# Convolution, feed-forward, differential attention, feed-forward and final norm over 1024 tokens

A Trainium2 kernel in raw Bass, and a series of changes to it. Each change is traced through the code, then its result is given.

The kernel keeps a 1024 by 1024 activation in SBUF as two halves, `LA` and `LB`, of 512 tokens and runs a convolution block, a feed-forward layer, eight attention heads, a second feed-forward layer and a final norm. The sync engine streams weight blocks into two `raw` stages; the scalar engine copies each block into a high part, the vector engine subtracts to get the low part, and the tensor engine multiplies both parts into PSUM. During attention the gpsimd engine passes or gain-scales each loaded block and halves the `bias` ramp once per head. The five engines are separate instruction streams, and explicit semaphores with running counts such as `w_lo`, `s_ev` and `pj_ev` order every hand-over between them. Counts inside a head are written as a multiple of `h` plus a constant.

## The inputs

The reference program's inputs, by name, type and shape:

~~~text
x: float32 [1, 1024, 1024]
conv_norm_g: float32 [1, 1024]
pw1_w: float32 [1, 1024, 2048]
pw1_b: float32 [1, 2048]
dw_w: float32 [1, 31, 1024]
dw_b: float32 [1, 1024]
conv_ln_g: float32 [1, 1024]
conv_ln_b: float32 [1, 1024]
pw2_w: float32 [1, 1024, 1024]
pw2_b: float32 [1, 1024]
kv_norm_g: float32 [1024]
w_k: float32 [1024, 1024]
w_v: float32 [1024, 1024]
attn_norm_g: float32 [1, 1024]
w_q: float32 [1, 1024, 1024]
lambda_q1: float32 [1, 64]
lambda_k1: float32 [1, 64]
lambda_q2: float32 [1, 64]
lambda_k2: float32 [1, 64]
subln_g: float32 [1, 128]
w_o: float32 [1, 1024, 1024]
ffn_norm_g: float32 [2, 1024]
ffn_w1: float32 [2, 1024, 2816]
ffn_w3: float32 [2, 1024, 2816]
ffn_w2: float32 [2, 2816, 1024]
final_norm_g: float32 [1024]
~~~

## The kernel

This version passes the check below. Parts that the changes do not touch are left out, as marked.

~~~python
import math
from contextlib import ExitStack
from dataclasses import dataclass
import concourse.bass as bass
from concourse import mybir
F32 = mybir.dt.float32
F32R = mybir.dt.float32r
F16 = mybir.dt.float16
ALU = mybir.AluOpType
ACT = mybir.ActivationFunctionType
AX_X = mybir.AxisListType.X
P = 128
D = 1024
T = 1024
HT = 512
KC = D // P
TB = T // P
F = 2816
FC = F // P
CW = 31
PAD = CW - 1
HEADS = 8
HD = 64
EPS = 1e-6
LAMBDA_INIT = 0.8 - 0.6 * math.exp(-0.3)
QK_SCALE = HD ** -0.5
Q_SHIFT = 2.0 ** -9
MASKED = -65504.0
RING = 4
LA, LB = 0, 1
# ... lines 31 to 42 left out
    def nh(self):
        return len(self.halves)
    def first(self, g):
        return sum(self.sizes[:g])
# ... lines 47 to 77 left out
BLOCKS = F1.block0 + F1.blocks()
# ... lines 79 to 91 left out
def square(v, k, hf=0):
    return v * KC + k if v < SUM_F1 else (SUM_F1 + 2 * (v - SUM_F1)) * KC + 2 * k + hf
OP_PW1, OP_LN_A, OP_F0A, OP_LN_B, OP_F0B, OP_ATT, OP_F1 = 0, 2, 3, 4, 5, 6, 8
TAPS0 = 16
CONV_OPS = CW + 1
STEPS = 5
MEAN_LAG = 2
CENTRE_AT, SUM_AT, ROOT_AT, SCALE_AT, SPLIT_AT = 55, 56, 60, 61, 63
ATT_SPLIT_AT, ATT_ROOT_AT = 4, 14
UP_END = F0A.blocks() - KC
VECS = {}
# ... lines 103 to 106 left out
NVEC = sum(r for _, r in VECS.values())
DWR = CW * KC // 2
KB = 1024
X_AT = 0
S_AT = 32 * KB
G_AT = S_AT + 64 * KB
RAW_AT = G_AT + 48 * KB
W_AT = RAW_AT + 8 * KB
RSTD_AT = W_AT + 32 * KB
R_AT = RSTD_AT + 4 * KB
SMALL_AT = R_AT + 18 * KB
UP = PAD + HT
def trunk(nc, a, out):
    with ExitStack() as ctx:
# ... lines 121 to 123 left out
        def sem(name):
            return ctx.enter_context(nc.semaphore(name))
# ... lines 126 to 186 left out
        ps = nc.alloc_psum_tensor("ps", [P, 8, HT], F32)
        def col(name, k=0):
            return vec[:, bass.ds(VECS[name][0] + k, 1)]
        def X(k, hf):
            return xT[:, 4 * hf:4 * hf + 4, k, :]
        def by_block(ap):
            return ap.rearrange("p (a b) -> p a b", b=P)
# ... lines 194 to 252 left out
        osq_ok = sem("osq_ok")
        ov_mm = sem("ov_mm")
        ostd_ok = sem("ostd_ok")
        orec_ok = sem("orec_ok")
        o_ev = sem("o_ev")
        o_hi = sem("o_hi")
        o_lo = sem("o_lo")
        wo_mm = sem("wo_mm")
        wo_ev = sem("wo_ev")
        y_ok = sem("y_ok")
        yt_mm = sem("yt_mm")
        yt_ev = sem("yt_ev")
        stored = sem("stored")
        block = ctx.enter_context(nc.Block())
        def flat(ap):
            return ap.rearrange("p a b -> p (a b)")
        Q_R, K_R, V_R, O_R = range(4)
        SLOT = {Q_R: 0, K_R: 1, V_R: 0, O_R: 3}
        def att_block(h, r):
            return h * 4 + (ATT0 + 3 + r)
        def att_stage(r):
            return (ATT0 + 3 + r) % 2
        def att_landed(h, r):
            return h * 32 + 16 * ((ATT0 + 3 + r) // 2 + 1)
        TR = 14
        FIRST_ORDER = (0, 2, 1, 3, 4, 5)
        TR_AT = [2 + sum(1 + j // 4 for j in range(i)) for i in range(TB)]
        BESIDE = [("w", "w", "w", ""), ("ppp", "ppw", "pppw", ""), ("ppp", "pp", "pwppw", ""),
                  ("ppw", "ppp", "wppp", ""), ("ppw", "pp", "wpp", "pp"), ("pp", "ppw", "pp", "w"),
                  ("pp", "p", "p", "p"), ("pp", "", "wwp", "ppw")]
        EARLY = BESIDE[TB - 1][2].count("w") + BESIDE[TB - 1][3].count("w")
# ... lines 284 to 306 left out
        def _(sp):
            for n, (name, (at0, rows)) in enumerate(VECS.items()):
                src = a[name]
                flat_src = src.rearrange("a (r p) -> (a r) p", p=P) if len(src.shape) == 2 else \
                    src.rearrange("(r p) -> r p", p=P)
                sp.dma_start(vrow[at0:at0 + rows, :], flat_src).then_inc(vec_in, 16)
            sp.dma_start(dwrow[:, :, :], a["dw_w"][0].rearrange("j (c p) -> (j c) p", p=P)
                         .rearrange("(s q) p -> q s p", s=2)).then_inc(vec_in, 16)
            for n, name in enumerate(("lambda_q1", "lambda_k1", "lambda_q2", "lambda_k2")):
                sp.dma_start(lamv[:, n, :], a[name].broadcast_to([P, HD])).then_inc(vec_in, 16)
            xin = a["x"][0].rearrange("(t p) d -> t p d", p=P)
            for t in range(2):
                sp.dma_start(xrow[:, t, :], xin[t]).then_inc(x_in[t], 16)
            def load(b, src):
                if b >= 2:
                    sp.wait_ge(w_lo, b - 1)
                sp.dma_start(raw[b % 2][:, 0:src.shape[1], :], src).then_inc(raw_in[b % 2], 16)
            pw1 = a["pw1_w"][0].rearrange("(k p) n -> p k n", p=P)
            pw2 = a["pw2_w"][0].rearrange("(k p) n -> p k n", p=P)
            def cols(w, n):
                return w[:, :, n * P:(n + 1) * P]
            for n in range(KC):
                load(gate_block(n), cols(pw1, KC + n))
                load(gate_block(n) + 1, cols(pw1, n))
                if n == 0:
                    for t in range(2, TB):
                        sp.dma_start(xrow[:, t, :], xin[t]).then_inc(x_in[t], 16)
            def ffn(f):
                u1 = w1[f.layer].rearrange("(k p) n -> p k n", p=P)
                u3 = w3[f.layer].rearrange("(k p) n -> p k n", p=P)
                u2 = w2[f.layer].rearrange("(k p) n -> p k n", p=P)
                for g, what, c, b in f.order():
                    c0 = f.first(g)
                    if what == "w2":
                        load(b, u2[:, c0:c0 + f.sizes[g], c * P:(c + 1) * P])
                    else:
                        load(b, cols(u1 if what == "w1" else u3, c0 + c))
# ... lines 344 to 352 left out
            def att_load(h, r, src):
                st = raw[att_stage(r)]
                sp.wait_ge(w_lo, att_block(h, r) - 1)
                sp.dma_start(st[:, :, :] if len(src.shape) == 3 else flat(st), src).then_inc(raw_in[att_stage(r)], 16)
            def qkv_cols(w, h):
                return w[:, :, bass.ds(h * P, P)]
            wo = a["w_o"][0]
            for b, w in enumerate((wq, wk, wv)):
                att_load(0, b - 3, qkv_cols(w, 0))
            def head_blocks(h):
                for r, w in ((Q_R, wq), (K_R, wk), (V_R, wv)):
                    att_load(h, r, qkv_cols(w, h + 1))
                att_load(h, O_R, wo[bass.ds(h * P, P), :])
            for h in range(HEADS - 1):
                head_blocks(h)
            att_load(HEADS - 1, 0, wo[(HEADS - 1) * P:HEADS * P, :])
            ffn(F1)
            for t in range(TB):
                sp.wait_ge(yt_ev, t + 1)
                sp.dma_start(out[0, t * P:(t + 1) * P, :], yout[:, t, :]).then_inc(stored, 16)
            sp.wait_ge(stored, 16 * TB)
        @block.gpsimd
        def _(pool):
            pool.memset(ident[:, :], 0.0).then_inc(consts, 1)
            pool.memset(ones[:, :], 1.0).then_inc(consts, 1)
            pool.memset(eps, EPS).then_inc(consts, 1)
            pool.wait_ge(consts, 1)
            pool.affine_select(out=ident[:, :], in_=ident[:, :], compare_op=ALU.not_equal, fill=1.0, base=0,
                               pattern=[[-1, P]], channel_multiplier=1).then_inc(consts, 1)
            pool.memset(upA[:, :, 0:PAD], 0.0).then_inc(zero_ok, 1)
            def att_passed(h, r, gain=None):
                pool.wait_ge(raw_in[att_stage(r)], att_landed(h, r))
                if gain is None:
                    pool.sem_inc(raw_ok, 1)
                else:
                    at0 = VECS[gain][0]
                    g = vec[:, at0:at0 + KC].unsqueeze(2).to_broadcast([P, KC, P])
                    rw = raw[att_stage(r)][:, :, :]
                    pool.tensor_tensor(rw, rw, g, ALU.mult).then_inc(raw_ok, 1)
                    pool.wait_ge(raw_ok, att_block(h, r) - ATT0 + 1)
            att_passed(0, -3, "attn_norm_g")
            att_passed(0, -2, "kv_norm_g")
            pool.wait_ge(s_lo, OP_F0B * KC)
            bt = bias[:, :]
            pool.iota(sc1[:, :], pattern=[[1, T]], base=-(T - P), channel_multiplier=-1,
                      allow_small_or_imprecise_dtypes=True).then_inc(bias_ok, 1)
            pool.wait_ge(bias_ok, 1)
            pool.tensor_scalar(bt, sc1[:, :], Q_SHIFT / QK_SCALE, 0.0, ALU.mult, ALU.add).then_inc(bias_ok, 1)
            def head_bias(h):
                pool.wait_ge(s_ev, h * (2 * TB) + 2)
                pool.wait_ge(bias_ok, 2 * h + 2)
                pool.tensor_scalar(bt, bt, 0.5, 0.0, ALU.mult, ALU.add).then_inc(bias_ok, 1)
                pool.wait_ge(bias_ok, 2 * h + 3)
                pool.affine_select(out=bias[:, T - P:T], in_=bias[:, T - P:T], compare_op=ALU.is_ge, fill=MASKED,
                                   base=0, pattern=[[-1, P]], channel_multiplier=1).then_inc(bias_ok, 1)
            att_passed(0, -1, "kv_norm_g")
            def head_pool(h):
                att_passed(h, Q_R, "attn_norm_g")
                head_bias(h)
                att_passed(h, K_R, "kv_norm_g")
                att_passed(h, V_R, "kv_norm_g")
                att_passed(h, O_R)
            head_bias(0)
            att_passed(0, Q_R, "attn_norm_g")
            att_passed(0, K_R, "kv_norm_g")
            att_passed(0, V_R, "kv_norm_g")
            att_passed(0, O_R)
            for h in range(1, HEADS - 1):
                head_pool(h)
            head_bias(HEADS - 1)
            att_passed(HEADS - 1, 0)
        @block.scalar
        def _(act):
            def squares(i, buf, src, ready, value):
                act.wait_ge(ready, value)
                if i >= 2:
                    act.wait_ge(sum_mm, i - 1)
                act.activation(buf[:, i % 2, :] if len(src.shape) == 2 else by_block(buf[:, i % 2, :]), src,
                               ACT.Square).then_inc(sq_ok, 1)
            def root(n, hf, i, bank=5):
                act.wait_ge(sum_mm, i + 1)
                act.activation(rstd[:, hf, :], ps[:, bank, :], ACT.Sqrt, bias=eps, scale=1.0 / D).then_inc(std_ok, 1)
            def hi(b):
                if b >= BLOCKS:
                    return
                s = b % RING
                n = down_size(b)
                if ATT0 <= b < F1.block0:
                    act.wait_ge(raw_ok, b - ATT0 + 1)
                else:
                    act.wait_ge(raw_in[b % 2], 16 * (b // 2 + 1))
                if b >= F1.block0 + RING or RING <= b < F1.block0:
                    act.wait_ge(mm, results_through(b - RING))
                elif b == F1.block0 + 2:
                    act.wait_ge(qk_lo, 2 * HEADS)
                elif b == F1.block0 + 3:
                    act.wait_ge(wo_mm, 16 * HEADS)
                elif b >= F1.block0:
                    act.wait_ge(pj_mm, 6 * HEADS)
                act.activation(flat(Wh[s][:, 0:n, :]), flat(raw[b % 2][:, 0:n, :]), ACT.Copy).then_inc(w_hi, 1)
            act.wait_ge(consts, 4)
            for t in range(TB):
# ... lines 455 to 459 left out
                if t == 3:
                    hi(0)
                    act.wait_ge(vec_ev, 3)
                    for k in range(KC):
                        act.wait_ge(xn_t, k + 1)
                        act.activation(Sh[:, LA, k, :], ps[:, k, :], ACT.Copy,
                                       scale=col("conv_norm_g", k)).then_inc(s_hi, 1)
                    hi(1)
            for k in range(KC):
                act.wait_ge(xn_t, KC + k + 1)
                act.activation(Sh[:, LB, k, :], ps[:, 4 + k % 4, :], ACT.Copy,
                               scale=col("conv_norm_g", k)).then_inc(s_hi, 1)
            act.wait_ge(lam_s, 2)
            act.activation(lexp, lsum, ACT.Exp).then_inc(lam_e, 1)
            def x_copies(q0):
                for q in range(q0, q0 + 4):
                    act.wait_ge(xr_t, q + 1)
                    act.activation(X(q % KC, q // KC), by_block(ps[:, 4 + q % 4, :]), ACT.Copy).then_inc(xr_ev, 1)
            for n in range(KC):
                for hf in (LA, LB):
                    hi(gate_block(n) + 2 + hf)
                    act.wait_ge(mm, 4 * n + 2 * hf + 1)
                    if n:
                        act.wait_ge(u_ok, 2 * n - 2 + hf + 1)
# ... lines 484 to 487 left out
                act.wait_ge(u_ok, 2 * n + 1)
                act.activation(upB[:, n, 0:PAD], upA[:, n, HT:UP], ACT.Copy).then_inc(pad_ok, 1)
            def mean(hf):
                act.wait_ge(mean_mm, KC * (hf + 1))
                act.activation(mu[:, :], ps[:, 4, :], ACT.Copy, scale=1.0 / D).then_inc(mu_ok, 1)
            def ln_square(hf, n):
                squares(square(SUM_LN_B if hf else SUM_LN_A, n), sq, (cvB if hf else cvA)[:, n, :],
                        xc_ok, KC * hf + n + 1)
            def ln_split(hf, n):
                c = (cvB if hf else cvA)[:, n, :]
                act.wait_ge(ln_t, KC * hf + n + 1)
                act.activation(c, c, ACT.Silu, bias=col("conv_ln_b", n), scale=col("conv_ln_g", n)).then_inc(ln_y, 1)
                act.wait_ge(ln_y, KC * hf + n + 1)
                if hf == LB and n == 0:
                    act.wait_ge(mm, F0A.result0 + UP_END)
                act.activation(Sh[:, LA, n, :], c, ACT.Copy).then_inc(s_hi, 1)
            mean(LA)
            for n in range(KC):
                ln_square(LA, n)
            root(0, LA, square(SUM_LN_A, KC - 1))
            for n in range(KC):
                ln_split(LA, n)
            for n in range(KC):
                hi(PW2A + n + 2)
                squares(square(SUM_F0A, n), sq, X(n, LA), x_ok, n + 1)
            root(1, LA, square(SUM_F0A, KC - 1))
            for n in range(KC):
                act.wait_ge(fx_ok, n + 1)
                act.activation(Sh[:, LA, n, :], tmp[:, n % 4, :], ACT.Copy, scale=col("ffn_norm_g", n)).then_inc(s_hi, 1)
            def ffn(f, beside):
                for i, (g, what, c, b) in enumerate(f.order()):
                    hi(b + 2)
                    beside(i)
                    for j, hf in enumerate(f.halves):
                        h = f.hidden(g, c, j)
                        act_in = tmp1[:, hf, 0, :] if f.nh == 2 else tmp[:, c % 2, :]
                        if what == "w1" and f.scaled:
                            r = f.result(b, j)
                            act.wait_ge(mm, f.result0 + r + 1)
                            if h >= 2:
                                act.wait_ge(g_ok, h - 1)
                            act.activation(act_in, ps[:, r % 4, :], ACT.Silu).then_inc(silu_ok, 1)
                        elif what == "w1":
                            act.wait_ge(t1_ok, f.plain(g, c, j) + 1)
                            act.activation(act_in, act_in, ACT.Silu).then_inc(silu_ok, 1)
                        elif what == "w3":
                            act.wait_ge(g_ok, h + 1)
                            if f.nh == 2:
                                act.activation(G1h[:, hf, c, :], tmp1[:, hf, 1, :], ACT.Copy).then_inc(hid_hi, 1)
                            else:
                                act.activation(G0h[:, c, :], tmp[:, 2 + c % 2, :], ACT.Copy).then_inc(hid_hi, 1)
            def beside_f0a(i):
                if i == CENTRE_AT:
# ... lines 541 to 550 left out
            for n in range(KC):
                hi(PW2B + n + 2)
                act.wait_ge(x_ok, KC + n + 1)
                act.activation(by_block(Sh[:, LB, n, :]), X(n, LB), ACT.Copy,
                               scale=col("ffn_norm_g", n)).then_inc(s_hi, 1)
                squares(square(SUM_F0B, n), sq, X(n, LB), x_ok, KC + n + 1)
            root(3, LB, square(SUM_F0B, KC - 1))
            def att_high(hf, n, f):
                act.wait_ge(add_ok, f.last_added(n, 0) + 1)
                act.activation(by_block(Sh[:, hf, n, :]), X(n, hf), ACT.Copy).then_inc(s_hi, 1)
            def att_square(hf, n, f):
                squares(square(SUM_ATT_A + hf, n), sq, X(n, hf), add_ok, f.last_added(n, 0) + 1)
# ... lines 563 to 571 left out
                if n < 2:
                    att_square(LB, n, F0B)
            for n in range(2, KC):
                att_square(LB, n, F0B)
            root(5, LB, square(SUM_ATT_B, KC - 1))
            def att_split(h, r, used_sem, used, slot=None):
                act.wait_ge(raw_ok, att_block(h, r) - ATT0 + 1)
                act.wait_ge(used_sem, used)
                act.activation(flat(Wh[SLOT[r] if slot is None else slot]), flat(raw[att_stage(r)]),
                               ACT.Copy).then_inc(w_hi, 1)
            def split_qk(h):
                act.wait_ge(pj_ev, h * 6 + 5)
                if h > 0:
                    act.wait_ge(s_mm, h * (2 * TB))
                act.activation(Qh[:, :], qS[:, :], ACT.Copy).then_inc(qk_hi, 1)
                act.activation(Kh[:, :], kS[:, :], ACT.Copy).then_inc(qk_hi, 1)
            def exps(h, i, c):
                w = (i + 1) * P
                act.wait_ge(s_ev, h * (2 * TB) + (2 * i + c + 3))
                v = (sc1[:, 0:w] if c else sc0[:, i % 2, 0:w])
                m = 2 * (i % 2) + c
                act.activation(v, v, ACT.Exp, bias=negmax[:, m:m + 1], scale=-1.0,
                               accum_out=rowsum[:, m:m + 1]).then_inc(e_ok, 1)
            def v_split(h, n):
                act.wait_ge(tr_mm, h * TR + (n + 1))
                act.activation(flat(Vh[:, 4 * n:4 * n + 4, :]), ps[:, 6, :], ACT.Copy).then_inc(tr_hi, 1)
            def weights_split(h, i, n):
                j0 = 4 * n
                nj = min(4, i + 1 - j0)
                act.wait_ge(tr_mm, h * TR + (TR_AT[i] + n + 1))
                act.activation(ATh[:, j0:j0 + nj, (i % 2) * P:(i % 2 + 1) * P],
                               ps[:, 6, 0:nj * P].rearrange("p (j q) -> p j q", q=P), ACT.Copy).then_inc(tr_hi, 1)
            def out_square(h, hf):
                act.wait_ge(pv_mm, h * 4 + (2 * hf + 2))
                act.activation(ob, ps[:, 7, :], ACT.Square).then_inc(osq_ok, 1)
            def out_root(h, hf):
                act.wait_ge(ov_mm, h * 2 + (hf + 1))
                act.activation(rb, ps[:, 1, :], ACT.Sqrt, bias=eps, scale=1.0 / P).then_inc(ostd_ok, 1)
            def out_hi(h, hf):
                act.wait_ge(o_ev, h * 2 + (hf + 2))
                act.activation(Oh[:, hf * HT:(hf + 1) * HT], ob, ACT.Copy, scale=sub_g).then_inc(o_hi, 1)
            def head(h, first=False, last=False):
                for i in range(TB):
                    more = i + 1 < TB
                    if i == 1 and not first:
                        out_root(h - 1, 1)
                    if i == 5:
                        out_root(h, 0)
                    if i == TB - 1 and not last:
                        split_qk(h + 1)
                    if more:
                        exps(h, i + 1, 0)
                    if i == 0:
                        v_split(h, 0)
                        if not first:
                            out_square(h - 1, 1)
                        if not last:
                            att_split(h, Q_R, pj_mm, h * 6 + 6)
                        exps(h, 1, 1)
                        v_split(h, 1)
                    weights_split(h, i, 0)
                    if more and i:
                        exps(h, i + 1, 1)
                    if i == 1 and not first:
                        out_hi(h - 1, 1)
                    if i == 2 and not last:
                        att_split(h, K_R, pj_mm, h * 6 + 4)
                    if i == 3 and not last:
                        att_split(h, V_R, pj_mm, h * 6 + 8)
                    if i >= 4:
                        weights_split(h, i, 1)
                    if i == 4:
                        out_square(h, 0)
                    if i == 5:
                        out_hi(h, 0)
                    if i == 6:
                        if first:
                            att_split(h, O_R, pj_mm, 1)
                        else:
                            att_split(h, 0 if last else O_R, wo_mm, h * 16, 3)
                if not last:
                    exps(h + 1, 0, 0)
                    exps(h + 1, 0, 1)
            act.wait_ge(raw_ok, 3)
            act.wait_ge(pj_mm, 3)
            act.activation(flat(Wh[0]), flat(raw[0]), ACT.Copy).then_inc(w_hi, 1)
            split_qk(0)
            exps(0, 0, 0)
            exps(0, 0, 1)
            head(0, first=True)
            for h in range(1, HEADS - 1):
                head(h)
            head(HEADS - 1, last=True)
            out_square(HEADS - 1, 1)
            out_root(HEADS - 1, 1)
            out_hi(HEADS - 1, 1)
            hi(F1.block0)
            hi(F1.block0 + 1)
            for n in range(KC):
                for hf in F1.halves:
                    act.wait_ge(wo_ev, HEADS * 16 + 1)
                    act.activation(by_block(Sh[:, hf, n, :]), X(n, hf), ACT.Copy,
                                   scale=col("ffn_norm_g", KC + n)).then_inc(s_hi, 1)
            for n in range(KC):
                for hf in F1.halves:
                    squares(square(SUM_F1, n, hf), sq1, X(n, hf), wo_ev, HEADS * 16 + 1)
            for hf in F1.halves:
                root(6 + hf, hf, square(SUM_F1, KC - 1, hf), 6 + hf)
# ... lines 680 to 685 left out
            for t in range(TB):
                act.wait_ge(yt_mm, t + 1)
                act.activation(yout[:, t, :], flat(ps[:, 2 * (t % 4):2 * (t % 4) + 2, :]),
                               ACT.Copy).then_inc(yt_ev, 1)
        @block.vector
        def _(dve):
# ... lines 692 to 694 left out
            def lo(b):
# ... lines 696 to 700 left out
                dve.tensor_tensor(flat(Wl[s][:, 0:n, :]), flat(raw[b % 2][:, 0:n, :]),
                                  flat(Wh[s][:, 0:n, :]).bitcast(F32), ALU.subtract).then_inc(w_lo, 1)
            def recip(n, hf):
                dve.wait_ge(std_ok, n + 1)
                dve.reciprocal(rstd[:, hf, :], rstd[:, hf, :]).then_inc(rstd_ok, 1)
            dve.wait_ge(vec_t, 3)
            dve.tensor_copy(vec[:, :], ps[:, 6, 0:NVEC]).then_inc(vec_ev, 1)
# ... lines 708 to 789 left out
            def ln_low(hf, n):
                dve.wait_ge(s_hi, ((OP_LN_B if hf else OP_LN_A)) * KC + n + 1)
                dve.tensor_tensor(Sl[:, LA, n, :], (cvB if hf else cvA)[:, n, :], Sh[:, LA, n, :].bitcast(F32),
                                  ALU.subtract).then_inc(s_lo, 1)
            dve.wait_ge(mu_ok, 1)
            dve.wait_ge(cv_ok, KC)
            for n in range(KC):
                centre(LA, n)
            recip(0, LA)
            dve.wait_ge(rstd_ok, 1)
            for n in range(KC):
                ln_scale(LA, n)
            for n in range(KC):
                ln_low(LA, n)
            def pw2_out(hf, n):
                r = (F0A.result0 if hf == LA else F0B.result0) - KC + n
                dve.wait_ge(mm, r + 1)
                dve.scalar_tensor_tensor(X(n, hf), by_block(ps[:, n % 4, :]), col("pw2_b", n), X(n, hf),
                                         ALU.add, ALU.add).then_inc(x_ok, 1)
            for n in range(KC):
                lo(PW2A + n + 2)
                pw2_out(LA, n)
            recip(1, LA)
            dve.wait_ge(rstd_ok, 2)
            for n in range(KC + 2):
                if n < KC:
                    if n >= 4:
                        dve.wait_ge(s_lo, OP_F0A * KC + n - 3)
                    dve.tensor_tensor(by_block(tmp[:, n % 4, :]), X(n, LA), by_block(rstd[:, LA, :]),
                                      ALU.mult).then_inc(fx_ok, 1)
                if n >= 2:
                    m = n - 2
                    dve.wait_ge(s_hi, OP_F0A * KC + m + 1)
                    dve.scalar_tensor_tensor(Sl[:, LA, m, :], tmp[:, m % 4, :], col("ffn_norm_g", m),
                                             Sh[:, LA, m, :].bitcast(F32), ALU.mult, ALU.subtract).then_inc(s_lo, 1)
            def ffn(f, beside):
                def low(g, c, j, hf):
                    h = f.hidden(g, c, j)
                    dve.wait_ge(hid_hi, h + 1)
                    if f.nh == 2:
                        dve.tensor_tensor(G1l[:, hf, c, :], tmp1[:, hf, 1, :], G1h[:, hf, c, :].bitcast(F32),
                                          ALU.subtract).then_inc(hid_lo, 1)
                    else:
                        dve.tensor_tensor(G0l[:, c, :], tmp[:, 2 + c % 2, :], G0h[:, c, :].bitcast(F32),
                                          ALU.subtract).then_inc(hid_lo, 1)
                left = None
                for i, (g, what, c, b) in enumerate(f.order()):
                    if left is not None:
                        for j, hf in enumerate(f.halves):
                            low(*left, j, hf)
                        left = None
                    lo(b + 2)
                    beside(i)
                    for j, hf in enumerate(f.halves):
                        r = f.result(b, j)
                        bank = r % 6 if f.nh == 2 else r % 4
                        h = f.hidden(g, c, j)
                        plain, gated = (tmp1[:, hf, 0, :], tmp1[:, hf, 1, :]) if f.nh == 2 else \
                            (tmp[:, c % 2, :], tmp[:, 2 + c % 2, :])
                        if what == "w1" and not f.scaled:
                            dve.wait_ge(mm, f.result0 + r + 1)
                            dve.tensor_tensor(plain, ps[:, bank, :], rstd[:, hf, :], ALU.mult).then_inc(t1_ok, 1)
                        elif what == "w3" and f.scaled:
                            dve.wait_ge(mm, f.result0 + r + 1)
                            dve.wait_ge(silu_ok, h + 1)
                            dve.tensor_tensor(gated, ps[:, bank, :], plain, ALU.mult).then_inc(g_ok, 1)
                            left = g, c
                        elif what == "w3":
                            t = f.plain(g, c, j)
                            dve.wait_ge(mm, f.result0 + r + 1)
                            dve.tensor_tensor(gated, ps[:, bank, :], rstd[:, hf, :], ALU.mult).then_inc(t3_ok, 1)
                            dve.wait_ge(t3_ok, t + 1)
                            dve.wait_ge(silu_ok, h + 1)
                            dve.tensor_tensor(gated, gated, plain, ALU.mult).then_inc(g_ok, 1)
                            left = g, c
                        elif what == "w2":
                            dve.wait_ge(mm, f.result0 + r + 1)
                            dve.tensor_tensor(X(c, hf), by_block(ps[:, bank, :]), X(c, hf), ALU.add).then_inc(add_ok, 1)
            def beside_f0a(i):
# ... lines 869 to 878 left out
                if SCALE_AT <= i < SCALE_AT + 2:
                    dve.wait_ge(rstd_ok, 3)
                    for n in range(4 * (i - SCALE_AT), 4 * (i - SCALE_AT) + 4):
                        ln_scale(LB, n)
# ... lines 883 to 886 left out
            def operand_low(op, hf, n, gain=None):
                dve.wait_ge(s_hi, op + 1)
                dve.scalar_tensor_tensor(by_block(Sl[:, hf, n, :]), X(n, hf), 1.0 if gain is None else gain,
                                         by_block(Sh[:, hf, n, :].bitcast(F32)), ALU.mult, ALU.subtract).then_inc(s_lo, 1)
            for n in range(KC):
                lo(PW2B + n + 2)
                pw2_out(LB, n)
                if n:
                    operand_low(OP_F0B * KC + n - 1, LB, n - 1, col("ffn_norm_g", n - 1))
            operand_low(OP_F0B * KC + KC - 1, LB, KC - 1, col("ffn_norm_g", KC - 1))
            recip(3, LB)
            dve.wait_ge(rstd_ok, 4)
            def beside_f0b(i):
                if ATT_SPLIT_AT <= i < ATT_SPLIT_AT + KC:
                    operand_low(OP_ATT * KC + i - ATT_SPLIT_AT, LA, i - ATT_SPLIT_AT)
                if i == ATT_ROOT_AT:
                    recip(4, LA)
            ffn(F0B, beside_f0b)
            for n in range(KC):
                operand_low((OP_ATT + 1) * KC + n, LB, n)
            ATT_STEPS = 3 * TB
            def att_lo(h, r, slot=None):
                sl = SLOT[r] if slot is None else slot
                dve.wait_ge(w_hi, att_block(h, r) + 1)
                dve.tensor_tensor(flat(Wl[sl]), flat(raw[att_stage(r)]), flat(Wh[sl]).bitcast(F32),
                                  ALU.subtract).then_inc(w_lo, 1)
            def projected(h, m, turn=None):
                cs = slice(m % 2 * HT, (m % 2 + 1) * HT)
                dve.wait_ge(pj_mm, h * 6 + ((m if turn is None else turn) + 1))
                if m == 4 and h > 0:
                    dve.wait_ge(o_lo, h * 2 - 1)
                if m < 2:
                    dve.scalar_tensor_tensor(qS[:, cs], ps[:, 0, :], Q_SHIFT, rstd[:, m % 2, :],
                                             ALU.mult, ALU.mult).then_inc(pj_ev, 1)
                else:
                    dve.tensor_tensor((kS, vS)[m // 2 - 1][:, cs], ps[:, 0, :], rstd[:, m % 2, :],
                                      ALU.mult).then_inc(pj_ev, 1)
            def qk_low(h):
                for n, (lo, hi, st) in enumerate(((Ql, Qh, qS), (Kl, Kh, kS))):
                    dve.wait_ge(qk_hi, h * 2 + (n + 1))
                    dve.tensor_tensor(lo[:, :], st[:, :], hi[:, :].bitcast(F32), ALU.subtract).then_inc(qk_lo, 1)
            def score_rows(h, i, c):
                w = (i + 1) * P
                b0 = (TB - 1 - i) * P
                dve.wait_ge(s_mm, h * (2 * TB) + (2 * i + c + 1))
                if c and i:
                    dve.wait_ge(a_ok, h * TB + i)
                m = 2 * (i % 2) + c
                dve.tensor_tensor_reduce(sc1[:, 0:w] if c else sc0[:, i % 2, 0:w],
                                         flat(ps[:, 2 + 2 * c:4 + 2 * c, :])[:, 0:w], bias[:, b0:b0 + w],
                                         -QK_SCALE / Q_SHIFT, 3e38, ALU.add, ALU.min, negmax[:, m:m + 1]).then_inc(s_ev, 1)
            def att_weights(h, i):
                w = (i + 1) * P
                p0 = sc0[:, i % 2, 0:w]
                m = 2 * (i % 2)
                dve.wait_ge(e_ok, h * (2 * TB) + (2 * i + 2))
                dve.reciprocal(rrow, rowsum[:, m:m + 2]).then_inc(att_s, 1)
                dve.wait_ge(att_s, h * ATT_STEPS + (3 * i + 1))
                dve.tensor_tensor(rlam, rrow[:, 1:2], neg_lam, ALU.mult).then_inc(att_s, 1)
                dve.wait_ge(att_s, h * ATT_STEPS + (3 * i + 2))
# ... lines 947 to 1021 left out
                    if i == 3 and not last:
                        att_lo(h, V_R)
                    if i >= 4:
                        weights_low(h, i, 1)
                    if i == 6:
                        att_lo(h, 0 if last else O_R, 3)
                    beside(i, 3, on_p, on_w)
                if not last:
                    dve.wait_ge(bias_ok, 2 * h + 6)
                    score_rows(h + 1, 0, 0)
                    score_rows(h + 1, 0, 1)
            for turn, m in enumerate(FIRST_ORDER):
                if turn == 2:
                    recip(5, LB)
                    dve.wait_ge(rstd_ok, 6)
                projected(0, m, turn)
                if turn == 2:
                    att_lo(0, -1, 0)
            qk_low(0)
            dve.wait_ge(bias_ok, 4)
            score_rows(0, 0, 0)
            score_rows(0, 0, 1)
            head(0, first=True)
            for h in range(1, HEADS - 1):
                head(h)
            head(HEADS - 1, last=True)
            for m in range(EARLY, KC):
                add_out(HEADS - 1, m, 2 + m % 4)
            out_recip(HEADS - 1, 1, 0)
            out_recip(HEADS - 1, 1, 1)
            out_norm(HEADS - 1, 1)
            out_low(HEADS - 1, 1)
            lo(F1.block0)
            lo(F1.block0 + 1)
            for m in range(KC, 2 * KC):
                add_out(HEADS - 1, m, 2 + m % 4)
# ... lines 1058 to 1060 left out
            for hf in F1.halves:
                recip(6 + hf, hf)
            dve.wait_ge(rstd_ok, 8)
            ffn(F1, lambda i: None)
            for hf in F1.halves:
                recip(8 + hf, hf)
                dve.wait_ge(rstd_ok, 9 + hf)
                for k in range(KC):
                    dve.scalar_tensor_tensor(X(k, hf), X(k, hf), col("final_norm_g", k), by_block(rstd[:, hf, :]),
                                             ALU.mult, ALU.mult).then_inc(y_ok, 1)
        @block.tensor
        def _(pe):
# ... lines 1073 to 1090 left out
            def dense(b, bank, src_h, src_l, chunks, free, value, ready=None):
# ... lines 1092 to 1094 left out
                for k in range(chunks):
                    if ready is not None:
                        ready(k)
                    ins = product(ps[:, bank, :], Wh[s][:, k, :], Wl[s][:, k, :], src_h[:, k, :], src_l[:, k, :],
                                  k == 0, k == chunks - 1)
                ins.then_inc(mm, 1)
            def s_ready(op):
                def ready(k):
# ... lines 1103 to 1181 left out
            def ffn(f, op, first, beside):
                for i, (g, what, c, b) in enumerate(f.order()):
                    for j, hf in enumerate(f.halves):
                        r = f.result(b, j)
                        bank = r % 6 if f.nh == 2 else r % 4
                        free, value = freed(f, r, first)
                        if what != "w2":
                            def ready(k):
                                pe.wait_ge(s_lo, op * KC + f.nh * k + j + 1)
                            dense(b, bank, Sh[:, hf], Sl[:, hf], KC, free, value, ready if i == 0 else None)
                        else:
                            def ready(k):
                                pe.wait_ge(hid_lo, f.hidden(g, k, j) + 1)
                            h, l = (G1h[:, hf], G1l[:, hf]) if f.nh == 2 else (G0h, G0l)
                            dense(b, bank, h, l, f.sizes[g], free, value, ready if c == 0 else None)
                    beside(i)
# ... lines 1198 to 1215 left out
            def project(h, m, k0, k1, ready=None):
                slot = (0, 1, 0)[m // 2]
                hf = m % 2
                for k in range(k0, k1):
                    if ready is not None:
                        pe.wait_ge(s_lo, ready + hf * KC + k + 1)
                    ins = product(ps[:, 0, :], Wh[slot][:, k, :], Wl[slot][:, k, :], Sh[:, hf, k, :], Sl[:, hf, k, :],
                                  k == 0, k == KC - 1)
                if k1 == KC:
                    ins.then_inc(pj_mm, 1)
# ... lines 1226 to 1246 left out
            def values(h, pair):
                i = 2 * pair + 1
                q0 = pair % 2 * 2 * P
                pe.wait_ge(tr_ev, h * TR + (TR_AT[i] + i // 4 + 2))
                if pair % 2 == 0:
                    pe.wait_ge(o_ev, h * 2 + (pair // 2 + 1))
                for j in range(i + 1):
                    c0 = P if j == i else 0
                    ins = product(ps[:, 7, q0 + c0:q0 + 2 * P], Vh[:, j, :], Vl[:, j, :],
                                  ATh[:, j, c0:2 * P], ATl[:, j, c0:2 * P], j == 0, j == i)
                ins.then_inc(pv_mm, 1)
# ... lines 1258 to 1269 left out
            def head(h, first=False, last=False):
                def on_p(m, k):
                    if last:
                        return
                    if k == 0:
                        if m % 2 == 0:
                            pe.wait_ge(w_lo, att_block(h, Q_R + m // 2) + 1)
                        pe.wait_ge(pj_ev, h * 6 + (6 + m + 1))
                    project(h + 1, m, k, k + 1)
                def on_w(dh, m):
                    if dh == 0:
                        if m == 0:
                            pe.wait_ge(w_lo, att_block(h, 0 if last else O_R) + 1)
                        unit(h, m)
                    elif not first:
                        unit(h - 1, m)
                for i in range(TB):
                    if i == 1 and not first:
                        out_sum(h - 1, 1, h * 16 - 15 + units_before(1))
                        pe.wait_ge(ostd_ok, h * 2)
                    if i == 5:
                        out_sum(h, 0, 1 if first else h * 16 - 15 + units_before(5))
                    if i + 1 < TB:
                        scores(h, i + 1, 0)
                    beside(i, 0, on_p, on_w)
                    if i == 5:
                        pe.wait_ge(ostd_ok, h * 2 + 1)
                    if i == 0:
                        if not first:
                            values(h - 1, 3)
                        v_turn(h, 0)
                    if i + 1 < TB:
                        scores(h, i + 1, 1)
                    if i == 0:
                        v_turn(h, 1)
                    if i % 2 == 0 and i:
                        values(h, i // 2 - 1)
                    beside(i, 1, on_p, on_w)
                    weights_turn(h, i, 0)
                    beside(i, 2, on_p, on_w)
                    if i >= 4:
                        weights_turn(h, i, 1)
                    beside(i, 3, on_p, on_w)
                if not last:
                    first_scores(h + 1)
            def first_scores(h):
                pe.wait_ge(qk_lo, h * 2 + 2)
                scores(h, 0, 0)
                scores(h, 0, 1)
            pe.wait_ge(add_ok, 6 * KC)
            for turn, m in enumerate(FIRST_ORDER):
                pe.wait_ge(w_lo, ATT0 + m // 2 + 1)
                pe.wait_ge(pj_ev, turn + 1)
                if turn in (1, 2):
                    for n in range(4 * (turn - 1), 4 * turn):
                        add_square(SUM_ATT_B, n)
                project(0, m, 0, KC, OP_ATT * KC)
            first_scores(0)
            head(0, first=True)
            for h in range(1, HEADS - 1):
                head(h)
            head(HEADS - 1, last=True)
            values(HEADS - 1, 3)
            pe.wait_ge(s_ev, HEADS * 2 * TB + 2)
            for m in range(EARLY, KC):
                unit(HEADS - 1, m, 2 + m % 4)
            out_sum(HEADS - 1, 1, HEADS * 16 - 15 + EARLY)
            for m in range(KC, 2 * KC):
                unit(HEADS - 1, m, 2 + m % 4)
            def beside_f1(i):
                if i == 0:
                    for n in range(KC):
# ... lines 1342 to 1356 left out
_INS = ["x", "conv_norm_g", "pw1_w", "pw1_b", "dw_w", "dw_b", "conv_ln_g", "conv_ln_b", "pw2_w", "pw2_b", "kv_norm_g",
        "w_k", "w_v", "attn_norm_g", "w_q", "lambda_q1", "lambda_k1", "lambda_q2", "lambda_k2", "subln_g", "w_o",
        "ffn_norm_g", "ffn_w1", "ffn_w3", "ffn_w2", "final_norm_g"]
def kernel(**inputs):
# ... lines 1361 to 1366 left out
    for name in _INS:
        v = _np.ascontiguousarray(inputs[name])
        arrays[f"in_{name}_dram"] = v
        args[name] = nc.dram_tensor(f"in_{name}_dram", v.shape, _mybir.dt.from_np(v.dtype), kind="ExternalInput").ap()
    out = nc.dram_tensor("out_0_dram", (1, T, D), F32, kind="ExternalOutput").ap()
# ... lines 1372 to 1375 left out
~~~

## The check

Each version is built for the chip and then run in the instruction-level simulator with its race detector on. The run must end, and the outputs must be finite and agree with the reference within bounds. A version can fail by a data race (a PSUM bank conflict among them), a semaphore race, a deadlock, NaN or inf, wrong values, a read of memory that it has not written, or a refusal by the build. The simulator fills memory that was never written with NaN and refuses most reads of bytes that still belong to an earlier tile.

## Change 1, to the kernel above

~~~diff
--- before.py
+++ after.py
@@ -262,8 +262,11 @@
         y_ok = sem("y_ok")
         yt_mm = sem("yt_mm")
         yt_ev = sem("yt_ev")
+        went_on = sem("went_on")
         stored = sem("stored")
         block = ctx.enter_context(nc.Block())
+        def apart(eng):
+            eng.sem_inc(went_on, 1)
         def flat(ap):
             return ap.rearrange("p a b -> p (a b)")
         Q_R, K_R, V_R, O_R = range(4)
@@ -363,7 +366,7 @@
                 for r, w in ((Q_R, wq), (K_R, wk), (V_R, wv)):
                     att_load(h, r, qkv_cols(w, h + 1))
                 att_load(h, O_R, wo[bass.ds(h * P, P), :])
-            for h in range(HEADS - 1):
+            with sp.Fori(0, HEADS - 1) as h:
                 head_blocks(h)
             att_load(HEADS - 1, 0, wo[(HEADS - 1) * P:HEADS * P, :])
             ffn(F1)
@@ -400,9 +403,12 @@
             pool.tensor_scalar(bt, sc1[:, :], Q_SHIFT / QK_SCALE, 0.0, ALU.mult, ALU.add).then_inc(bias_ok, 1)
             def head_bias(h):
                 pool.wait_ge(s_ev, h * (2 * TB) + 2)
+                apart(pool)
                 pool.wait_ge(bias_ok, 2 * h + 2)
+                apart(pool)
                 pool.tensor_scalar(bt, bt, 0.5, 0.0, ALU.mult, ALU.add).then_inc(bias_ok, 1)
                 pool.wait_ge(bias_ok, 2 * h + 3)
+                apart(pool)
                 pool.affine_select(out=bias[:, T - P:T], in_=bias[:, T - P:T], compare_op=ALU.is_ge, fill=MASKED,
                                    base=0, pattern=[[-1, P]], channel_multiplier=1).then_inc(bias_ok, 1)
             att_passed(0, -1, "kv_norm_g")
@@ -417,7 +423,7 @@
             att_passed(0, K_R, "kv_norm_g")
             att_passed(0, V_R, "kv_norm_g")
             att_passed(0, O_R)
-            for h in range(1, HEADS - 1):
+            with pool.Fori(1, HEADS - 1) as h:
                 head_pool(h)
             head_bias(HEADS - 1)
             att_passed(HEADS - 1, 0)
@@ -581,7 +587,7 @@
                                ACT.Copy).then_inc(w_hi, 1)
             def split_qk(h):
                 act.wait_ge(pj_ev, h * 6 + 5)
-                if h > 0:
+                if not isinstance(h, int) or h > 0:
                     act.wait_ge(s_mm, h * (2 * TB))
                 act.activation(Qh[:, :], qS[:, :], ACT.Copy).then_inc(qk_hi, 1)
                 act.activation(Kh[:, :], kS[:, :], ACT.Copy).then_inc(qk_hi, 1)
@@ -659,12 +665,10 @@
             exps(0, 0, 0)
             exps(0, 0, 1)
             head(0, first=True)
-            for h in range(1, HEADS - 1):
+            with act.Fori(1, HEADS - 1) as h:
                 head(h)
             head(HEADS - 1, last=True)
             out_square(HEADS - 1, 1)
-            out_root(HEADS - 1, 1)
-            out_hi(HEADS - 1, 1)
             hi(F1.block0)
             hi(F1.block0 + 1)
             for n in range(KC):
@@ -904,6 +908,8 @@
             ffn(F0B, beside_f0b)
             for n in range(KC):
                 operand_low((OP_ATT + 1) * KC + n, LB, n)
+            recip(5, LB)
+            dve.wait_ge(rstd_ok, 6)
             ATT_STEPS = 3 * TB
             def att_lo(h, r, slot=None):
                 sl = SLOT[r] if slot is None else slot
@@ -913,7 +919,7 @@
             def projected(h, m, turn=None):
                 cs = slice(m % 2 * HT, (m % 2 + 1) * HT)
                 dve.wait_ge(pj_mm, h * 6 + ((m if turn is None else turn) + 1))
-                if m == 4 and h > 0:
+                if m == 4 and not (isinstance(h, int) and h == 0):
                     dve.wait_ge(o_lo, h * 2 - 1)
                 if m < 2:
                     dve.scalar_tensor_tensor(qS[:, cs], ps[:, 0, :], Q_SHIFT, rstd[:, m % 2, :],
@@ -931,6 +937,7 @@
                 dve.wait_ge(s_mm, h * (2 * TB) + (2 * i + c + 1))
                 if c and i:
                     dve.wait_ge(a_ok, h * TB + i)
+                apart(dve)
                 m = 2 * (i % 2) + c
                 dve.tensor_tensor_reduce(sc1[:, 0:w] if c else sc0[:, i % 2, 0:w],
                                          flat(ps[:, 2 + 2 * c:4 + 2 * c, :])[:, 0:w], bias[:, b0:b0 + w],
@@ -1031,9 +1038,6 @@
                     score_rows(h + 1, 0, 0)
                     score_rows(h + 1, 0, 1)
             for turn, m in enumerate(FIRST_ORDER):
-                if turn == 2:
-                    recip(5, LB)
-                    dve.wait_ge(rstd_ok, 6)
                 projected(0, m, turn)
                 if turn == 2:
                     att_lo(0, -1, 0)
@@ -1042,7 +1046,7 @@
             score_rows(0, 0, 0)
             score_rows(0, 0, 1)
             head(0, first=True)
-            for h in range(1, HEADS - 1):
+            with dve.Fori(1, HEADS - 1) as h:
                 head(h)
             head(HEADS - 1, last=True)
             for m in range(EARLY, KC):
@@ -1326,7 +1330,7 @@
                 project(0, m, 0, KC, OP_ATT * KC)
             first_scores(0)
             head(0, first=True)
-            for h in range(1, HEADS - 1):
+            with pe.Fori(1, HEADS - 1) as h:
                 head(h)
             head(HEADS - 1, last=True)
             values(HEADS - 1, 3)
~~~

The change turns the head loops into `Fori` loops with `apart` increments, removes the closing `out_root` and `out_hi`, and moves `recip(5, LB)` ahead of every `projected` call. Two things are to be checked: whether `std_ok` can reach 6 before any `projected` has raised `pj_ev`, and whether `ostd_ok` and `o_hi` reach the counts awaited for the last head.

`recip(5, LB)` starts with `dve.wait_ge(std_ok, n + 1)`, so the vector engine needs `std_ok` at 6 before its first `projected`. The sixth root is `root(5, LB, square(SUM_ATT_B, KC - 1))`, behind `att_square(LB, n, F0B)` for n = 2 to 7. `squares` holds the n = 2 one until `sum_mm` is `SUM_ATT_B * KC + 1`, the count of the first product of that sum. The tensor engine issues that product through `add_square(SUM_ATT_B, 0)` in turn 1, behind `pe.wait_ge(pj_ev, turn + 1)`, which asks for 2.

Turn 0 passes its wait for 1 before any projection exists, so one count is a seed. The second comes from `projected(0, m, turn)` at turn 0, which now stands behind the reciprocal. Vector waits for scalar, scalar for tensor, tensor for vector: a deadlock with `pj_ev` at 1 and `std_ok` at 5.

The closing removal is a second fault: 8 roots for first halves and 7 for second halves leave `ostd_ok` and `o_hi` at 15 for 16 halves. It lies after `head(HEADS - 1, last=True)`, and no engine gets past this circle to it.

Verdict: it deadlocks.

Result: the version deadlocked.

~~~text
DeadlockException: Deadlock detected!
simulate(): machine quiescent with 8 timeline(s) still parked — deadlock:
  Core 0: PE waits for DVE, DVE waits for ACT, ACT waits for PE.
  The program has branches, so an instruction said to be still to come may never run.
  Core 0: PE is stuck at I-11719 (EventSemaphore, just before kernel.py:1143): pj_ev (Sem155) is 1 and must be >= 2. DVE I-5000 (TensorScalarPtr, kernel.py:925) would add 1, but comes 2 instructions after I-4997, where DVE is stuck; 17 more instructions would add to it.
  Core 0: DVE is stuck at I-4997 (Reciprocal, kernel.py:709): std_ok (Sem131) is 5 and must be >= 6. ACT I-1942 (Activation, kernel.py:440) would add 1, but comes 12 instructions after I-1925, where ACT is stuck; 4 more instructions would add to it.
[cut]
~~~

## Change 2, to the kernel above

~~~diff
--- before.py
+++ after.py
@@ -262,8 +262,11 @@
         y_ok = sem("y_ok")
         yt_mm = sem("yt_mm")
         yt_ev = sem("yt_ev")
+        went_on = sem("went_on")
         stored = sem("stored")
         block = ctx.enter_context(nc.Block())
+        def apart(eng):
+            eng.sem_inc(went_on, 1)
         def flat(ap):
             return ap.rearrange("p a b -> p (a b)")
         Q_R, K_R, V_R, O_R = range(4)
@@ -363,7 +366,7 @@
                 for r, w in ((Q_R, wq), (K_R, wk), (V_R, wv)):
                     att_load(h, r, qkv_cols(w, h + 1))
                 att_load(h, O_R, wo[bass.ds(h * P, P), :])
-            for h in range(HEADS - 1):
+            with sp.Fori(0, HEADS - 1) as h:
                 head_blocks(h)
             att_load(HEADS - 1, 0, wo[(HEADS - 1) * P:HEADS * P, :])
             ffn(F1)
@@ -417,7 +420,7 @@
             att_passed(0, K_R, "kv_norm_g")
             att_passed(0, V_R, "kv_norm_g")
             att_passed(0, O_R)
-            for h in range(1, HEADS - 1):
+            with pool.Fori(1, HEADS - 1) as h:
                 head_pool(h)
             head_bias(HEADS - 1)
             att_passed(HEADS - 1, 0)
@@ -581,7 +584,7 @@
                                ACT.Copy).then_inc(w_hi, 1)
             def split_qk(h):
                 act.wait_ge(pj_ev, h * 6 + 5)
-                if h > 0:
+                if not isinstance(h, int) or h > 0:
                     act.wait_ge(s_mm, h * (2 * TB))
                 act.activation(Qh[:, :], qS[:, :], ACT.Copy).then_inc(qk_hi, 1)
                 act.activation(Kh[:, :], kS[:, :], ACT.Copy).then_inc(qk_hi, 1)
@@ -659,7 +662,7 @@
             exps(0, 0, 0)
             exps(0, 0, 1)
             head(0, first=True)
-            for h in range(1, HEADS - 1):
+            with act.Fori(1, HEADS - 1) as h:
                 head(h)
             head(HEADS - 1, last=True)
             out_square(HEADS - 1, 1)
@@ -913,7 +916,7 @@
             def projected(h, m, turn=None):
                 cs = slice(m % 2 * HT, (m % 2 + 1) * HT)
                 dve.wait_ge(pj_mm, h * 6 + ((m if turn is None else turn) + 1))
-                if m == 4 and h > 0:
+                if m == 4 and not (isinstance(h, int) and h == 0):
                     dve.wait_ge(o_lo, h * 2 - 1)
                 if m < 2:
                     dve.scalar_tensor_tensor(qS[:, cs], ps[:, 0, :], Q_SHIFT, rstd[:, m % 2, :],
@@ -931,6 +934,7 @@
                 dve.wait_ge(s_mm, h * (2 * TB) + (2 * i + c + 1))
                 if c and i:
                     dve.wait_ge(a_ok, h * TB + i)
+                apart(dve)
                 m = 2 * (i % 2) + c
                 dve.tensor_tensor_reduce(sc1[:, 0:w] if c else sc0[:, i % 2, 0:w],
                                          flat(ps[:, 2 + 2 * c:4 + 2 * c, :])[:, 0:w], bias[:, b0:b0 + w],
@@ -1042,7 +1046,7 @@
             score_rows(0, 0, 0)
             score_rows(0, 0, 1)
             head(0, first=True)
-            for h in range(1, HEADS - 1):
+            with dve.Fori(1, HEADS - 1) as h:
                 head(h)
             head(HEADS - 1, last=True)
             for m in range(EARLY, KC):
@@ -1326,7 +1330,7 @@
                 project(0, m, 0, KC, OP_ATT * KC)
             first_scores(0)
             head(0, first=True)
-            for h in range(1, HEADS - 1):
+            with pe.Fori(1, HEADS - 1) as h:
                 head(h)
             head(HEADS - 1, last=True)
             values(HEADS - 1, 3)
~~~

The change turns the per-head loops of all five engines into `Fori` loops, rewrites two guards on `h`, and adds an `apart` increment of `went_on` in `score_rows`. Two things are to be checked: whether `head_bias`'s back-to-back waits on `s_ev` and `bias_ok` hold with a register `h`, and whether `split_qk` and `projected` keep their `s_mm` and `o_lo` waits inside the loops.

`bias_ok` holds 2 after `iota` and the first `tensor_scalar`, and each `head_bias` adds 2, so head h begins at `2 * h + 2` and its `tensor_scalar` makes `2 * h + 3`. `score_rows` adds 16 to `s_ev` per head; `exps` waits for `2 * i + c + 3` where `score_rows` is call 2i + c + 1, so the count runs two ahead. `s_ev` at 16h + 2 therefore means that every `bias` read of head h - 1 is over. Both waits still stand before the `tensor_scalar` in the Pool stream, and a register `h` from 1 to 6 gives the unrolled values. The place holds.

`head(h)` calls `split_qk(h + 1)`. A register fails `isinstance(h, int)`, so the wait for `s_mm` at 16 per finished head stays; only the integer 0 skips it. The new guard in `projected` likewise drops the `o_lo` wait for the integer 0 alone, and head 0's calls for head 1 still wait.

`went_on` is created here and only incremented, by `apart`, so its count holds nothing back. Loop bounds match the old ranges.

Verdict: it passes the check.

Result: the version passed the check.

## Change 3, to the kernel above

~~~diff
--- before.py
+++ after.py
@@ -262,8 +262,11 @@
         y_ok = sem("y_ok")
         yt_mm = sem("yt_mm")
         yt_ev = sem("yt_ev")
+        went_on = sem("went_on")
         stored = sem("stored")
         block = ctx.enter_context(nc.Block())
+        def apart(eng):
+            eng.sem_inc(went_on, 1)
         def flat(ap):
             return ap.rearrange("p a b -> p (a b)")
         Q_R, K_R, V_R, O_R = range(4)
@@ -363,7 +366,7 @@
                 for r, w in ((Q_R, wq), (K_R, wk), (V_R, wv)):
                     att_load(h, r, qkv_cols(w, h + 1))
                 att_load(h, O_R, wo[bass.ds(h * P, P), :])
-            for h in range(HEADS - 1):
+            with sp.Fori(0, HEADS - 1) as h:
                 head_blocks(h)
             att_load(HEADS - 1, 0, wo[(HEADS - 1) * P:HEADS * P, :])
             ffn(F1)
@@ -400,9 +403,12 @@
             pool.tensor_scalar(bt, sc1[:, :], Q_SHIFT / QK_SCALE, 0.0, ALU.mult, ALU.add).then_inc(bias_ok, 1)
             def head_bias(h):
                 pool.wait_ge(s_ev, h * (2 * TB) + 2)
+                apart(pool)
                 pool.wait_ge(bias_ok, 2 * h + 2)
+                apart(pool)
                 pool.tensor_scalar(bt, bt, 0.5, 0.0, ALU.mult, ALU.add).then_inc(bias_ok, 1)
                 pool.wait_ge(bias_ok, 2 * h + 3)
+                apart(pool)
                 pool.affine_select(out=bias[:, T - P:T], in_=bias[:, T - P:T], compare_op=ALU.is_ge, fill=MASKED,
                                    base=0, pattern=[[-1, P]], channel_multiplier=1).then_inc(bias_ok, 1)
             att_passed(0, -1, "kv_norm_g")
~~~

The change turns the sync engine's loop over `head_blocks` into a `Fori` loop and adds three `apart` increments of `went_on` to `head_bias`. Two things are to be checked: whether `att_load`'s `w_lo` waits and weight slices take the right values from a register `h`, and whether `head_bias`'s waits still order its two writes of `bias` with the increments in between.

`att_load` waits for `w_lo` at `att_block(h, r) - 1`, the same b - 1 rule as `load`, with b = 4h + ATT0 + 3 + r. Trips h = 0 to 6 load 28 blocks, from ATT0 + 3 to ATT0 + 30, and the call after the loop loads ATT0 + 31. `att_stage(r)` omits h because 4h is even, so stage and semaphore are fixed at build. `qkv_cols(w, h + 1)` starts at column 128(h + 1), at most 896, and `wo[bass.ds(h * P, P), :]` at row 128h, each 128 wide. A register gives the numbers the unrolled loop had.

In `head_bias` the `tensor_scalar` follows both waits, and `affine_select` follows `pool.wait_ge(bias_ok, 2 * h + 3)`, the count that the `tensor_scalar` raises. The Trainium skill's "GPSIMD Engine Reference" says that consecutive Pool instructions are no barrier between the cores and that a wait on the producer's completion semaphore is; that wait is still there.

The three `sem_inc` add to `went_on`, a semaphore made by this diff and awaited by none of its lines. They alter no awaited count, and both writes of `bias` stay ordered.

Verdict: it passes the check.

Result: the version passed the check.
